# A change to a kernel

A Trainium2 kernel in raw Bass. Each change is traced through the code before it is run; then its result is given, and at the end why.

## The inputs

From the reference program:

~~~python
D_MODEL = 1024
BATCH = 1
SEQ = 512
DEPTH = 2
D_MIX = D_MODEL
DN_HEADS = 4
DN_DK = 128
DN_DV = 128
DN_CONV = 4
DN_CHUNK = 64
DN_WIDTH = DN_HEADS * DN_DV
DN_KEY_WIDTH = DN_HEADS * DN_DK
GLA_HEADS = 4
GLA_DK = 64
GLA_DV = 128
GLA_GATE_RANK = 16
GLA_TAU = 16.0
GLA_CHUNK = 16
GLA_WIDTH = GLA_HEADS * GLA_DV
GLA_KEY_WIDTH = GLA_HEADS * GLA_DK
IN_SIZES = (DN_KEY_WIDTH, DN_KEY_WIDTH, DN_WIDTH,
            DN_WIDTH,
            DN_HEADS, DN_HEADS,
            GLA_KEY_WIDTH, GLA_KEY_WIDTH, GLA_WIDTH,
            GLA_WIDTH,
            GLA_GATE_RANK)
D_IN_PROJ = 3 * 512 + 512 + 4 + 4 + 256 + 256 + 512 + 512 + 16
DEEPNORM_ALPHA = (2.0 * DEPTH) ** 0.25
DEEPNORM_BETA = (8.0 * DEPTH) ** -0.25
NORM_EPS = 1e-6
N_MIXERS = 3
BLOCK = 128
EPS = 1e-6
NEG = -1e30
SB_HEADS = 16
SB_HEAD_DIM = 64
DIL_GROUPS = ((128, 1), (512, 4), (2048, 16))
DIL_HEADS = 8
DIL_HEAD_DIM = 64
N_BUCKETS = 32
BUCKET_MAX_DIST = 2048
MLA_HEADS = 16
MLA_Q_RANK = 384
def setup_inputs(seed=0):
    out = dict(first_inputs(seed))
    for name, value in second_inputs(seed + 1).items():
        if name != "x":
            out[name + "_2"] = value
    return out
def setup_inputs(seed=0):
    import zlib
    import numpy as np
    out = dict(_drawn_inputs(seed))
    spreads = {}
    factors = {'gla_gate_b': 3.691, 'dn_norm_g': 7.785, 'gla_norm_g': 8.0}
    for name, (base, spread) in spreads.items():
        noise = np.random.default_rng([zlib.crc32(name.encode()), seed]).standard_normal(out[name].shape)
        drawn = base * np.exp(spread * noise) if base else spread * noise
        out[name] = __import__('jax').numpy.asarray(drawn.astype(out[name].dtype))
    for name, factor in factors.items():
        out[name] = (out[name] * factor).astype(out[name].dtype)
    return out
~~~

## The kernel

This version passes the check below. Parts that the changes do not touch are left out, as marked.

~~~python
import math
from collections import Counter, namedtuple
from contextlib import ExitStack, contextmanager
import numpy as np
import concourse.bass as bass
from concourse import mybir
F32 = mybir.dt.float32
F32R = mybir.dt.float32r
I32 = mybir.dt.int32
ALU = mybir.AluOpType
ACT = mybir.ActivationFunctionType
AX_X = mybir.AxisListType.X
P = 128
T = 512
D = 1024
KD = D // P
TT = T // P
LAYERS = 2
CHUNK = 2048
NORM_EPS = 1e-6
HEADS = 4
QKV = 12
GLA_SCALE = 64 ** -0.5
GLA_TAU = 16.0
# ... lines 25 to 30 left out
DIL_HEADS = 8
DIL_GROUPS = 3
# ... lines 33 to 39 left out
FF = 2816
KF = FF // P
DOWN_CHUNKS = 16
DOWN_BLOCKS = KF // 2
# ... lines 44 to 48 left out
AT_UP = (AT_STICK_OUT + OUT_CHUNKS, AT_DILATED_OUT + DIL_OUT_CHUNKS)
# ... lines 50 to 52 left out
AT_LOGITS = 32
N_SMALL = AT_LOGITS + 2 * HEADS
N_LAYER = C_SMALL + KD * N_SMALL
C_GAIN, C_FTAP, C_FBIAS = np.cumsum([0, 2 * 4 * KD, 2 * 3 * 2 * KF]).tolist()
N_SECOND = C_FBIAS + 2 * 2 * KF
LEVELS = (1, 2, 4, 8, 16, 32, 64)
K_IDENT, K_ONES, K_INCL, K_NEGTRI, K_NEGONES, K_FLIP, K_LEVEL = [P * n for n in range(7)]
# ... lines 60 to 119 left out
def groups(eng, first, end, total, body):
    if first == 0:
        body(0)
        first = 1
    last = end == total and total > 1
# ... lines 125 to 134 left out
class Stream:
# ... lines 136 to 139 left out
        self.weights, self.base, self.chunks, self.cols = weights, base, chunks, cols
# ... lines 141 to 144 left out
    def load(self, sp, s):
# ... lines 146 to 156 left out
        if self.ahead is not None:
            weights, index, cols = self.ahead
# ... lines 159 to 161 left out
    def input_high(self, act, s, first=0, end=None):
# ... lines 163 to 169 left out
    def input_low(self, dve, s, first=0, end=None):
# ... lines 171 to 174 left out
    def low(self, dve, s, c, u):
# ... lines 176 to 202 left out
    def products(self, pe, s, i, ps, freed=None, per_tile=1):
# ... lines 204 to 212 left out
    def token_products(self, pe, s, i, ps, tokens=None):
# ... lines 214 to 223 left out
def operands(nc, k, inputs, cols=CHUNK):
# ... lines 225 to 231 left out
def hybrid_projections(nc, k, layer, h):
    ps, par = k.ps, h.par
    taps = par[:, C_TAP:C_TAP + 4 * QKV].rearrange("p (w c a) -> p w c a", w=4, a=1)
    n_groups = PROJ_CHUNKS // 2
    with operands(nc, k, KD), ExitStack() as stack, \
# ... lines 237 to 240 left out
        with nc.Block() as block:
# ... lines 242 to 246 left out
            def _(pe):
# ... lines 248 to 256 left out
                logits = slice(AT_LOGITS, N_SMALL)
# ... lines 258 to 331 left out
def delta_gates(nc, k, h, a):
    ps, par, con = k.ps, h.par, k.con
    ones, ident, incl = con[:, K_ONES:K_ONES + P], con[:, K_IDENT:K_IDENT + P], con[:, K_INCL:K_INCL + P]
    q, kk, v = h.qkv[:, 0:4], h.qkv[:, 4:8], h.qkv[:, 8:12]
    with ExitStack() as stack, phase(
# ... lines 337 to 342 left out
        inv = sb("inverse_norm", [P, 2, T])
# ... lines 344 to 351 left out
        last = sb("to_last", [P, 2, HEADS, TT])
# ... lines 353 to 355 left out
        with nc.Block() as block:
            @block.scalar
            def _(act):
# ... lines 359 to 364 left out
                act.activation(b16(3), b16(2), ACT.Exp, scale=-1.0).then_inc(s.gate_act, 1)
                act.wait_ge(s.gate_act, 4)
                act.activation(b16(4), b16(3), ACT.Ln, bias=con[:, K_ONE:K_ONE + 1]).then_inc(s.gate_act, 1)
                for j in range(9):
                    if j < 8:
                        if j >= 2:
                            act.wait_ge(s.square_sum, j - 1)
                        act.activation(sq[:, j % 2], h.qkv[:, j], ACT.Square).then_inc(s.square, 1)
                    if j >= 1:
# ... lines 374 to 377 left out
                        act.activation(inv[:, n % 2], ps[:, 4 + n % 2], ACT.Ln,
                                       bias=con[:, K_EPS:K_EPS + 1]).then_inc(s.inv_ln, 1)
                        act.wait_ge(s.inv_ln, n + 1)
                        if n < HEADS:
                            act.activation(inv[:, n % 2], inv[:, n % 2], ACT.Exp, scale=-0.5,
                                           bias=con[:, K_QLN:K_QLN + 1]).then_inc(s.inv_norm, 1)
                        else:
                            act.activation(inv[:, n % 2], inv[:, n % 2], ACT.Exp, scale=-0.5).then_inc(s.inv_norm, 1)
                for n in range(HEADS):
                    act.wait_ge(s.row, 2 * n + 1)
                    act.activation(erow[:, n], ps[:, (2 * n) % 4], ACT.Exp).then_inc(s.row_exp, 1)
                    act.wait_ge(s.diff, 4 * n + 4)
                    act.activation(decay[:, :, n], decay[:, :, n], ACT.Exp).then_inc(s.decay, 1)
                act.wait_ge(s.last_arg, HEADS)
                act.activation(last[:, 1], last[:, 0], ACT.Exp).then_inc(s.last_exp, 1)
            @block.vector
            def _(dve):
                dtb = par[:, C_DTB:C_DTB + HEADS].unsqueeze(1).to_broadcast([P, TT, HEADS])
                dve.tensor_tensor(b16(1), ba[:, :, HEADS:], dtb, ALU.add).then_inc(s.gate_dve, 1)
                dve.wait_ge(s.gate_act, 1)
                dve.tensor_scalar(b16(5), b16(0), 1.0, None, ALU.add).then_inc(s.gate_dve, 1)
# ... lines 399 to 401 left out
                dve.scalar_tensor_tensor(b16(6), b16(1), 0.0, b16(4), ALU.max, ALU.add).then_inc(s.gate_dve, 1)
                dve.wait_ge(s.gate_dve, 4)
                rate = gt[:, 7, 0:HEADS].unsqueeze(1).to_broadcast([P, TT, HEADS])
                dve.scalar_tensor_tensor(g[:], b16(6), -1.0, rate, ALU.mult, ALU.mult).then_inc(s.g_ready, 1)
                dve.wait_ge(s.gcol_sum, 1)
                dve.tensor_copy(gcol[:], ps[:, 6, 0:16].rearrange("p (t h) -> p t h", t=TT)).then_inc(s.gcol, 1)
                for j in range(8):
                    dve.wait_ge(s.inv_norm, j + 1)
                    dve.tensor_tensor(h.qkv[:, j], h.qkv[:, j], inv[:, j % 2], ALU.mult).then_inc(s.normed, 1)
                dve.wait_ge(s.gcol, 1)
                for n in range(HEADS):
                    row = ps[:, (2 * n) % 4].rearrange("p (t i) -> p t i", t=TT)
                    dve.wait_ge(s.row_exp, n + 1)
                    for t in range(TT):
                        dve.tensor_scalar(decay[:, t, n], row[:, t], gcol[:, t, n:n + 1], 0.0,
                                          ALU.subtract, ALU.min).then_inc(s.diff, 1)
                    dve.tensor_tensor(last[:, 0, n], row[:, :, P - 1], gcol[:, :, n], ALU.subtract).then_inc(s.last_arg, 1)
                    dve.wait_ge(s.row, 2 * n + 2)
                    dve.wait_ge(s.normed, 4 + n + 1)
                    dve.tensor_tensor(kb[:, n], kk[:, n], ps[:, (2 * n + 1) % 4], ALU.mult).then_inc(s.kb, 1)
                    dve.wait_ge(s.kb, n + 1)
                    dve.tensor_tensor(a.kbg[:, n], kb[:, n], erow[:, n], ALU.mult).then_inc(s.scaled, 1)
                for n in range(2 * HEADS):
                    hd = n % HEADS
                    dve.wait_ge(s.turned, n + 1)
                    if n == HEADS:
                        dve.wait_ge(s.last_exp, 1)
                    src = ps[:, 6 + n % 2].rearrange("p (t e) -> p t e", t=TT)
                    col = beta[:, :, hd] if n < HEADS else last[:, 1, hd]
                    dst = a.vb if n < HEADS else a.kdec
                    dve.tensor_tensor(dst[:, :, hd], src, col.unsqueeze(2).to_broadcast([P, TT, P]),
                                      ALU.mult).then_inc(s.turned_read, 1)
                for n in range(2 * TT):
                    t = n % TT
                    dve.wait_ge(s.pair, n + 1)
                    dve.wait_ge(s.masked, HEADS)
                    dst = a.at if n < TT else a.attn
                    dve.tensor_tensor(dst[:, t], ps[:, n % 2].rearrange("p (h i) -> p h i", h=HEADS),
                                      decay[:, t], ALU.mult).then_inc(s.pair_read, 1)
            @block.gpsimd
            def _(pool):
                pool.wait_ge(s.gate_dve, 3)
                pool.wait_ge(s.g_ready, 1)
                for n in range(2 * HEADS):
                    if n >= 2:
                        pool.wait_ge(s.row, n - 1)
                    base, col = (incl, g) if n % 2 == 0 else (ident, beta)
                    pool.tensor_tensor(spread[:, n % 2], base.unsqueeze(1).to_broadcast([P, TT, P]),
                                       col[:, :, n // 2].unsqueeze(2).to_broadcast([P, TT, P]),
                                       ALU.mult).then_inc(s.spread, 1)
                for n in range(HEADS):
                    pool.wait_ge(s.row_exp, n + 1)
                    pool.wait_ge(s.normed, n + 1)
                    pool.tensor_tensor(a.qg[:, n], q[:, n], erow[:, n], ALU.mult).then_inc(s.scaled, 1)
                    pool.tensor_copy(a.elast[:, n], erow[:, n].rearrange("p (t i) -> p t i", t=TT)[:, :, P - 1]) \
                        .then_inc(s.scaled, 1)
                    pool.wait_ge(s.decay, n + 1)
                    pool.affine_select(out=decay[:, :, n], in_=decay[:, :, n], compare_op=ALU.is_ge, fill=0.0, base=0,
                                       pattern=[[0, TT], [1, P]], channel_multiplier=-1).then_inc(s.masked, 1)
            @block.tensor
            def _(pe):
                pe.wait_ge(s.g_ready, 1)
                pe.matmul(ps[:, 6, 0:16], incl, g[:].rearrange("p t h -> p (t h)"), start=True, stop=True) \
                    .then_inc(s.gcol_sum, 1)
                for j in range(8):
                    pe.wait_ge(s.square, j + 1)
                    if j >= 2:
                        pe.wait_ge(s.inv_ln, j - 1)
                    pe.matmul(ps[:, 4 + j % 2], ones, sq[:, j % 2], start=True, stop=True).then_inc(s.square_sum, 1)
                for n in range(2 * HEADS):
                    pe.wait_ge(s.spread, n + 1)
                    if n >= 4:
                        pe.wait_ge(s.kb, (n - 4) // 2 + 1)
                        pe.wait_ge(s.last_arg, (n - 4) // 2 + 1)
                    pe.matmul(ps[:, n % 4], ones, spread[:, n % 2].rearrange("p t i -> p (t i)"),
                              start=True, stop=True).then_inc(s.row, 1)
                pe.wait_ge(s.gcol, 1)
                for n in range(2 * HEADS):
                    src = v if n < HEADS else kk
                    if n >= 2:
                        pe.wait_ge(s.turned_read, n - 1)
                    if n >= HEADS:
                        pe.wait_ge(s.normed, n + 1)
                    for t in range(TT):
                        mm = pe.transpose(ps[:, 6 + n % 2, t * P:(t + 1) * P],
                                          src[:, n % HEADS, t * P:(t + 1) * P], ident)
                    mm.then_inc(s.turned, 1)
                pe.wait_ge(s.kb, HEADS)
                for n in range(2 * TT):
                    cols = slice((n % TT) * P, (n % TT + 1) * P)
                    if n >= 2:
                        pe.wait_ge(s.pair_read, n - 1)
                    for hd in range(HEADS):
                        mm = pe.matmul(ps[:, n % 2, hd * P:(hd + 1) * P], kk[:, hd, cols],
                                       (kb if n < TT else q)[:, hd, cols], start=True, stop=True)
                    mm.then_inc(s.pair, 1)
def solve_and_decay(nc, k, h, a, gla):
    ps, con, par = k.ps, k.con, h.par
# ... lines 500 to 515 stand in the diff
        q, kk = h.gqk[:, 0:2], h.gqk[:, 2:4]
        cq = [v.rearrange("p f (t i) -> p (f t) i", i=P) for v in (bsum, kend)]
        def bank(n):
            return ps[:, n].rearrange("p (h i) -> p h i", h=HEADS)
        def lower(v, n):
# ... lines 521 to 533 stand in the diff
                        pe.wait_ge(s.inv, 4 * n + t - 1)
# ... lines 535 to 591 stand in the diff
                        .then_inc(s.act_step, 1)
                act.wait_ge(s.act_step, 2)
                act.activation(la, lx, ACT.Abs).then_inc(s.act_step, 1)
                act.wait_ge(s.act_step, 3)
# ... lines 596 to 612 stand in the diff
                act.activation(gla.f_last[:], cq[0][:, :, P - 1].rearrange("p (f t) -> p f t", f=2), ACT.Exp) \
                    .then_inc(s.end_exp, 1)
# ... lines 615 to 724 stand in the diff
    with ExitStack() as stack, phase(nc, "zero", "carried", "rest", "solved", "values", "out", "out_copy", "added", "state",
                                     "gla_out", "gla_out_copy", "gla_added", "gla_state", "squared") as s:
        st = stack.enter_context(sbuf(nc, "state", [P, HEADS, P], F32))
        z = stack.enter_context(sbuf(nc, "rest", [P, HEADS, P], F32))
        vn = stack.enter_context(sbuf(nc, "new_values", [P, HEADS, P], F32))
        gst = stack.enter_context(sbuf(nc, "gla_state", [P, HEADS, P], F32))
        def bank(n):
            return ps[:, n].rearrange("p (h i) -> p h i", h=HEADS)
        with nc.Block() as block:
            @block.tensor
            def _(pe):
                def gla_adds(t):
                    for hd in range(HEADS):
                        mm = pe.matmul(bank(4 + 2 * (t % 2))[:, hd], gla.k_end[:, t, hd // 2],
                                       h.gv[:, t, hd * P:(hd + 1) * P], start=True, stop=True)
                    mm.then_inc(s.gla_added, 1)
                def gla_outputs(t, heads, last):
                    cols = slice(t * P, (t + 1) * P)
                    for hd in heads:
                        out = bank(5 + 2 * (t % 2))[:, hd]
                        pe.matmul(out, gst[:, hd], gla.q_sum[:, hd // 2, cols], start=True, stop=False)
                        mm = pe.matmul(out, h.gv[:, t, hd * P:(hd + 1) * P], gla.scores[:, t, 2 * (hd % 2) + hd // 2],
                                       start=False, stop=True)
                    if last:
                        mm.then_inc(s.gla_out, 1)
                pe.wait_ge(s.zero, 2)
                for t in range(TT):
                    cols = slice(t * P, (t + 1) * P)
                    if t >= 1:
                        pe.wait_ge(s.state, 4 * t)
                    for hd in range(HEADS):
                        mm = pe.matmul(bank(0)[:, hd], a.kbg[:, hd, cols], st[:, hd], start=True, stop=True)
                    mm.then_inc(s.carried, 1)
                    gla_adds(t)
                    pe.wait_ge(s.rest, t + 1)
                    for hd in range(HEADS):
                        mm = pe.matmul(bank(1)[:, hd], a.inv_t[:, t, hd], z[:, hd], start=True, stop=True)
# ... lines 762 to 768 left out
                    for hd in range(HEADS):
                        mm = pe.matmul(bank(2)[:, hd], a.kdec[:, t, hd], vn[:, hd], start=True, stop=True)
# ... lines 771 to 773 left out
                    for hd in range(HEADS):
                        pe.matmul(bank(3)[:, hd], st[:, hd], a.qg[:, hd, cols], start=True, stop=False)
                        mm = pe.matmul(bank(3)[:, hd], vn[:, hd], a.attn[:, t, hd], start=False, stop=True)
# ... lines 777 to 779 left out
            def _(dve):
                dve.memset(st[:], 0.0).then_inc(s.zero, 1)
                dve.memset(gst[:], 0.0).then_inc(s.zero, 1)
                for t in range(TT):
                    dve.wait_ge(s.carried, t + 1)
                    dve.tensor_tensor(z[:], a.vb[:, t], bank(0), ALU.subtract).then_inc(s.rest, 1)
                    dve.wait_ge(s.added, t + 1)
                    dve.wait_ge(s.out, t + 1)
                    for hd in range(HEADS):
                        dve.scalar_tensor_tensor(st[:, hd], st[:, hd], a.elast[:, hd, t:t + 1], bank(2)[:, hd],
                                                 ALU.mult, ALU.add).then_inc(s.state, 1)
                    dve.wait_ge(s.gla_added, t + 1)
                    dve.wait_ge(s.gla_out, t + 1)
                    for hd in range(HEADS):
                        rows = slice(64 * (hd % 2), 64 * (hd % 2) + 64)
                        dve.scalar_tensor_tensor(gst[rows, hd], gst[rows, hd], gla.f_last[rows, hd // 2, t:t + 1],
                                                 bank(4 + 2 * (t % 2))[rows, hd], ALU.mult, ALU.add) \
                            .then_inc(s.gla_state, 1)
            @block.scalar
            def _(act):
                for t in range(TT):
# ... lines 801 to 803 left out
                    act.copy(vn[:], bank(1)).then_inc(s.values, 1)
                    act.wait_ge(s.out, t + 1)
                    act.copy(h.qkv[:, 0:HEADS, t * P:(t + 1) * P], bank(3)).then_inc(s.out_copy, 1)
                    act.wait_ge(s.gla_out, t + 1)
                    act.copy(h.qkv[:, HEADS:2 * HEADS, t * P:(t + 1) * P], bank(5 + 2 * (t % 2))) \
                        .then_inc(s.gla_out_copy, 1)
            @block.gpsimd
            def _(pool):
                for t in range(TT):
                    for mixer, copied in enumerate((s.out_copy, s.gla_out_copy)):
                        heads, cols = slice(mixer * HEADS, (mixer + 1) * HEADS), slice(t * P, (t + 1) * P)
                        pool.wait_ge(copied, t + 1)
                        pool.tensor_tensor(squares[:, heads, cols], h.qkv[:, heads, cols], h.qkv[:, heads, cols],
                                           ALU.mult).then_inc(s.squared, 1)
def head_norms(nc, k, h, squares):
    ps, con, par = k.ps, k.con, h.par
    ones, eps = con[:, K_ONES:K_ONES + P], con[:, K_EPS:K_EPS + 1]
    with ExitStack() as stack, phase(nc, "square_sum", "inv_ln", "inv_norm", "gained", "normed") as s:
        inv = stack.enter_context(sbuf(nc, "inverse_norm", [P, 2, T], F32))
        with nc.Block() as block:
# ... lines 824 to 828 left out
            def _(act):
                for j in range(2 * HEADS):
# ... lines 831 to 833 left out
                    act.activation(inv[:, j % 2], ps[:, j], ACT.Ln, bias=eps, scale=1.0 / P).then_inc(s.inv_ln, 1)
                    act.wait_ge(s.inv_ln, j + 1)
                    act.activation(inv[:, j % 2], inv[:, j % 2], ACT.Exp, scale=-0.5).then_inc(s.inv_norm, 1)
            @block.vector
            def _(dve):
                for j in range(2 * HEADS):
                    gain = C_DNG if j < HEADS else C_GLG
                    dve.wait_ge(s.inv_norm, j + 1)
                    dve.scalar_tensor_tensor(h.qkv[:, j], h.qkv[:, j], par[:, gain:gain + 1], inv[:, j % 2],
                                             ALU.mult, ALU.mult).then_inc(s.gained, 1)
            @block.gpsimd
            def _(pool):
                for j in range(2 * HEADS):
                    pool.wait_ge(s.gained, j + 1)
                    pool.tensor_tensor(h.qkv[:, j], h.qkv[:, j], h.z[:, j], ALU.mult).then_inc(s.normed, 1)
# ... lines 849 to 853 left out
def add_squares(eng, s, sq, total):
    for tile in range(1, KD):
# ... lines 856 to 858 left out
        eng.tensor_tensor(total[:], total[:] if tile > 1 else sq[:, 0], sq[:, tile % 3], ALU.add).then_inc(s.added, 1)
def output_product(nc, k, weights, base, source, inputs, chunks, out, ahead, alpha=None):
    ps = k.ps
# ... lines 862 to 864 left out
    with operands(nc, k, inputs), ExitStack() as stack, phase(nc, *GEMM, "square", "added", landed=k.landed) as s:
        sq = stack.enter_context(sbuf(nc, "squares", [P, 3, T], F32)) if alpha is None else None
        st = Stream(k, weights, base, chunks, CHUNK, per, inputs, source, ahead)
        with nc.Block() as block:
# ... lines 869 to 895 left out
            def _(dve):
                st.low(dve, s, 0, 0)
                st.input_low(dve, s)
                for c in range(chunks):
                    if c + 1 < chunks:
                        st.low(dve, s, c + 1, (c + 1) % 2)
                    for n in range(per):
                        tile = per * c + n
                        dve.wait_ge(s.made, tile + 1)
                        src = ps[:, tile % 4]
# ... lines 906 to 921 left out
def layer_norm(nc, k, h):
    ps, con, par, x = k.ps, k.con, h.par, k.x
    ones, eps = con[:, K_ONES:K_ONES + P], con[:, K_EPS:K_EPS + 1]
    with ExitStack() as stack, phase(nc, "total", "mean", "centred", "square", "square_sum", "inv_ln", "inv_norm",
# ... lines 926 to 928 left out
        inv = stack.enter_context(sbuf(nc, "inverse_deviation", [P, T], F32))
# ... lines 930 to 961 left out
def hybrid_layer(nc, k, layer):
    with ExitStack() as stack:
        def sb(name, shape):
            return stack.enter_context(sbuf(nc, name, shape, F32))
        h = named(
            par=sb("layer_parameters", [P, N_LAYER]), w2=sb("gate_w2_sb", [16, 2 * P]),
            qkv=sb("qkv", [P, QKV, T]), z=sb("gates_z", [P, 2 * HEADS, T]), gqk=sb("gla_qk", [P, 4, T]),
# ... lines 969 to 975 left out
        with ExitStack() as inner:
# ... lines 977 to 984 left out
            gla = named(scores=sb2("gla_scores", [P, TT, HEADS, P]), q_sum=sb2("q_sum", [P, 2, T]),
# ... lines 986 to 1010 left out
def rms_norm(nc, k, source, gain, squares, out=None, measure=False, store=None):
    ps, con, x = k.ps, k.con, k.x
    ones, eps = con[:, K_ONES:K_ONES + P], con[:, K_EPS:K_EPS + 1]
    with ExitStack() as stack, phase(nc, "square", "added", "square_sum", "inv_ln", "inv_norm", "scaled", "done",
                                     "done_pool", "new_square", "new_sum", "stored") as s:
        sq = stack.enter_context(sbuf(nc, "squares", [P, 3, T], F32))
        inv = stack.enter_context(sbuf(nc, "inverse_rms", [P, T], F32))
# ... lines 1018 to 1080 left out
        ps = k.ps
# ... lines 1082 to 1122 left out
def stick_attention(nc, k, qk, v, out):
    ps, con = k.ps, k.con
# ... lines 1125 to 1128 left out
    with ExitStack() as stack, phase(nc, "z", "capped", "exp", "log", "softplus", "masked", "later", "sums", "weights",
# ... lines 1130 to 1138 left out
        with nc.Block() as block:
            @block.tensor
            def _(pe):
                def scores(u):
# ... lines 1143 to 1145 left out
                    for y in range(2):
                        rows = slice(64 * y, 64 * y + 64)
# ... lines 1148 to 1150 left out
                def sums(u):
# ... lines 1152 to 1231 left out
            def _(pool):
# ... lines 1233 to 1236 left out
                for u in range(n_units + 1):
                    if u < n_units:
# ... lines 1239 to 1244 left out
                        new, old = later[:, (u + 1) % 2], later[:, u % 2]
# ... lines 1246 to 1256 left out
def feed_forward(nc, k, layer, m, ahead):
    ps, con, x = k.ps, k.con, k.x
# ... lines 1259 to 1269 left out
    def gain(which, j):
        at = C_GAIN + (4 * layer + which) * KD + j
        return k.second[:, at:at + 1]
    with operands(nc, k, KD), ExitStack() as stack, phase(
# ... lines 1274 to 1280 left out
        up = sb("up_scaled", [P, 2, 2, T])
        y = sb("conv", [P, 2, 2, T])
        sq = sb("squares", [P, 3, T])
        inv = sb("inverse_rms", [P, 2, T])
        def load(sp, c):
            sp.wait_ge(s.split, c - 1)
            if c >= chunks:
                weights, index, cols = ahead
                sp.dma_start(raw[:, c % 2, 0:cols], weights[index + c - chunks]).then_inc(k.next_landed[c % 2], 16)
            elif is_up(c):
                at = AT_UP[layer] + c // half_chunks * DOWN_BLOCKS + c % half_chunks
                sp.dma_start(raw[:, c % 2], k.w_stream[at]).then_inc(k.landed[c % 2], 16)
            else:
                at = layer * DOWN_CHUNKS + c // half_chunks * KD + c % half_chunks - DOWN_BLOCKS
                sp.dma_start(raw[:, c % 2, 0:down_cols], k.w_down[at]).then_inc(k.landed[c % 2], 16)
        def high(act, c):
            if c >= chunks:
                return
            cols = CHUNK if is_up(c) else down_cols
# ... lines 1300 to 1303 left out
        def low(dve, c):
            if c >= chunks:
                return
            cols = CHUNK if is_up(c) else down_cols
# ... lines 1308 to 1317 left out
        with nc.Block() as block:
# ... lines 1319 to 1323 left out
            def _(pe):
# ... lines 1325 to 1336 left out
                for step in range(KD + behind):
                    if step < KD:
                        pe.wait_ge(s.in_lo, step + 1)
                    for c in range(2):
                        kk = step - behind * c
# ... lines 1342 to 1348 left out
                for c in range(2, chunks):
                    pe.wait_ge(s.split, c + 1)
                    half, at = c // half_chunks, c % half_chunks
# ... lines 1352 to 1373 left out
            def _(act):
# ... lines 1375 to 1398 left out
                for c in range(chunks):
                    half, at = c // half_chunks, c % half_chunks
# ... lines 1401 to 1432 left out
            def _(dve):
# ... lines 1434 to 1451 left out
                def scale(q, n, yy):
                    dve.wait_ge(s.made, q + 1)
                    if n >= 2:
                        dve.wait_ge(s.tap, 2 * (n - 1))
                    dve.tensor_tensor(up[:, n % 2, yy], ps[:, q % banks], inv[:, 1], ALU.mult).then_inc(s.freed, 1)
# ... lines 1457 to 1468 left out
                for c in range(chunks):
                    half, at = c // half_chunks, c % half_chunks
# ... lines 1471 to 1497 left out
    ps = k.ps
# ... lines 1499 to 1524 left out
def dilated_projections(nc, k, source, q, kk, v):
    n_groups = DIL_CHUNKS // 2
    with operands(nc, k, KD), phase(nc, *GEMM, landed=k.landed) as s:
        st = Stream(k, k.w_stream, AT_DILATED, DIL_CHUNKS, CHUNK, 2, KD, source,
                    (k.w_stream, AT_DILATED_OUT, CHUNK))
        ps = k.ps
# ... lines 1531 to 1535 left out
        with nc.Block() as block:
# ... lines 1537 to 1546 left out
            def _(act):
                st.high(act, s, 0, 0)
                st.input_high(act, s)
                for i in range(6):
                    for u in range(2):
                        st.high(act, s, 2 * i + u + 1, 1 - u)
                        for n in range(2):
                            tile = 4 * i + 2 * u + n
                            src = ps[:, 2 * u + n]
# ... lines 1556 to 1578 left out
    ps, con = k.ps, k.con
    ident = con[:, K_IDENT:K_IDENT + P]
# ... lines 1581 to 1686 left out
def dilated_merge(nc, k, num, top, total, out):
    ps, con = k.ps, k.con
    ident = con[:, K_IDENT:K_IDENT + P]
    G = DIL_GROUPS
    with ExitStack() as stack, phase(nc, "turned", "rows", "step", "exp", "weight", "columns", "column", "scaled",
                                     "features", "merged") as s:
        rows = stack.enter_context(sbuf(nc, "top_and_total", [DIL_HEADS, 2, G, T], F32))
        low = stack.enter_context(sbuf(nc, "least_negative", [DIL_HEADS, T], F32))
# ... lines 1695 to 1819 left out
        rows = stack.enter_context(sbuf(nc, "bias_rows_sb", [DIL_HEADS, DIL_GROUPS, 384], F32))
# ... lines 1821 to 1858 left out
        k.con, k.x, k.raw = sb("constants", [P, N_CONST]), sb("residual", [P, KD, T]), sb("weights_raw", [P, 2, CHUNK])
        k.second = sb("second_parameters", [P, N_SECOND])
        k.ps = stack.enter_context(nc.psum_tensor("psum", [P, 8, T], F32))
# ... lines 1862 to 1889 left out
    at = np.cumsum([0, 1536, 512, 8, 512, 512, 512, 16])
# ... lines 1891 to 1893 left out
        qkv, z, ba, gqk, gv, gz, gr = (w[:, a:b] for a, b in zip(at[:-1], at[1:]))
# ... lines 1895 to 1900 left out
    up = [paired_chunks(w[:, :FF], w[:, FF:]) for w in ffn_w_up_2]
# ... lines 1902 to 1923 left out
~~~

## The check

Each version is built for the chip and then run in the instruction-level simulator with its race detector on. The run must end, and the outputs must be finite and agree with the reference within bounds. A version can fail by a data race, a semaphore race, a deadlock, NaN or inf, wrong values, a read of memory that it has not written, or a refusal by the build. The simulator fills memory that was never written with NaN and refuses most reads of bytes that still belong to an earlier tile.

## Change 1, to the kernel above

~~~diff
--- before.py
+++ after.py
@@ -500,16 +500,20 @@
     ident = con[:, K_IDENT:K_IDENT + P]
     reset = con[:, K_RESET:K_RESET + T]
     n_levels = len(LEVELS)
+    last = n_levels - 1
+    half = P // 2
+    first_step, steps = TT, TT * n_levels
+    n_pairs = TT * (n_levels + 1)
     with ExitStack() as stack, phase(
             nc, "coupling", "left", "left_copy", "both", "inv", "inv_t",
-            "logits", "act_step", "log_f", "sums", "filled", "slot_filled", "apart", "falls", "scaled", "pair", "taken",
-            "end_arg", "end_exp", "k_end", "turned", "turned_read") as s:
+            "zero_left", "zero_both", "logits", "act_step", "log_f", "sums", "filled", "slot_filled", "apart", "falls", "scaled", "pair",
+            "taken", "end_arg", "end_exp", "k_end", "turned", "turned_read") as s:
         x = stack.enter_context(sbuf(nc, "inverse", [P, TT, HEADS, P], F32))
         ct = stack.enter_context(sbuf(nc, "coupling", [P, TT, HEADS, P], F32))
         cx = stack.enter_context(sbuf(nc, "coupled", [P, TT, HEADS, P], F32))
         xt = a.inv_t
         fall, qs, ks = [h.qkv[:, 4 * n:4 * n + 4].rearrange("p (s f) i -> p s f i", s=2) for n in range(3)]
-        kend = h.qkv[:, 0:2]
+        kend = h.qkv[:, 2:4]
         lx = gla.k_end[:].rearrange("p t f d -> p (t f d)").rearrange("p (f i) -> p f i", f=2)
         la = gla.q_sum[:]
         bsum = lx
@@ -521,13 +525,24 @@
             return v.rearrange("p h (b i) -> p (h b) i", i=2 * LEVELS[n])[:, :, 0:LEVELS[n]]
         def upper(v, n):
             return v.rearrange("p h (b i) -> p (h b) i", i=2 * LEVELS[n])[:, :, LEVELS[n]:]
-        def pair_bank(n, t):
-            return 4 + 2 * ((4 * n + t) % 2)
+        def corners():
+            return [slice(half * r, half * r + half) for r in range(2)]
+        def left_bank(t):
+            return bank(t % 2)
+        def both_bank(t, y):
+            return bank(2 + 2 * (t % 2) + y)
+        def pair_of(m):
+            if first_step <= m < first_step + TT:
+                return m - first_step
+            if m >= first_step + 2 * TT and m - 2 * TT < n_pairs:
+                return m - 2 * TT
+            return None
         with nc.Block() as block:
             @block.tensor
             def _(pe):
                 def left(n, t):
-                    pe.wait_ge(s.coupling, 4 * n + t + 1)
+                    if n < last:
+                        pe.wait_ge(s.coupling, 4 * n + t + 1)
                     if n:
                         pe.wait_ge(s.inv, 4 * (n - 1) + t + 1)
                     if 4 * n + t in (2, 3, 4, 5):
@@ -535,57 +550,77 @@
                     elif n:
                         pe.wait_ge(s.left_copy, 4 * (n - 1) + t - 1)
                     for hd in range(HEADS):
-                        mm = pe.matmul(bank(t % 2)[:, hd], ct[:, t, hd], x[:, t, hd] if n else ident, start=True, stop=True)
+                        if n == last:
+                            mm = pe.matmul(left_bank(t)[half:, hd, 0:half], a.at[0:half, t, hd, half:],
+                                           x[0:half, t, hd, 0:half], start=True, stop=True)
+                            continue
+                        for r in corners():
+                            mm = pe.matmul(left_bank(t)[r, hd, r], ct[r, t, hd, r], x[r, t, hd, r] if n else ident[r, r],
+                                           start=True, stop=True)
                     mm.then_inc(s.left, 1)
                 def both(n, t):
                     pe.wait_ge(s.left_copy, 4 * (n - 1) + t + 1)
-                    pe.wait_ge(s.inv, min(4 * n + t, 4 * (n_levels - 1)))
-                    pe.wait_ge(s.inv_t, 4 * n + t)
+                    if 4 * (n - 1) + t < 2:
+                        pe.wait_ge(s.zero_both, 1)
+                    pe.wait_ge(s.inv, min(4 * n + t - 1, 4 * last))
+                    pe.wait_ge(s.inv_t, 4 * n + t - 1)
                     for hd in range(HEADS):
-                        if n < n_levels - 1:
-                            pe.matmul(bank(2)[:, hd], xt[:, t, hd], cx[:, t, hd], start=True, stop=True)
-                    for hd in range(HEADS):
-                        mm = pe.matmul(bank(3)[:, hd], cx[:, t, hd], xt[:, t, hd], start=True, stop=True)
+                        if n == last:
+                            mm = pe.matmul(both_bank(t, 1)[0:half, hd, half:], cx[half:, t, hd, 0:half],
+                                           xt[half:, t, hd, half:], start=True, stop=True)
+                            continue
+                        for r in corners():
+                            pe.matmul(both_bank(t, 0)[r, hd, r], xt[r, t, hd, r], cx[r, t, hd, r], start=True, stop=True)
+                        for r in corners():
+                            mm = pe.matmul(both_bank(t, 1)[r, hd, r], cx[r, t, hd, r], xt[r, t, hd, r],
+                                           start=True, stop=True)
                     mm.then_inc(s.both, 1)
-                def pair(n, t):
+                def pair(j):
+                    n, t = j // TT, j % TT
                     if n:
                         pe.wait_ge(s.scaled, 2 * n)
-                    if 4 * n + t >= 2:
-                        pe.wait_ge(s.taken, 4 * n + t - 1)
-                    if 4 * n + t == 1:
+                    if j:
+                        pe.wait_ge(s.taken, j)
+                    else:
                         pe.wait_ge(s.act_step, 2)
                     cols = slice(t * P, (t + 1) * P)
                     for hd in range(HEADS):
                         rows = slice(64 * (hd % 2), 64 * (hd % 2) + 64)
                         ka, qa = (ks[:, (n - 1) % 2], qs[:, (n - 1) % 2]) if n else (kk, q)
-                        mm = pe.matmul(bank(pair_bank(n, t) + hd % 2)[:, hd // 2], ka[rows, hd // 2, cols],
+                        mm = pe.matmul(bank(6 + hd % 2)[:, hd // 2], ka[rows, hd // 2, cols],
                                        qa[rows, hd // 2, cols], start=True, stop=True)
                     mm.then_inc(s.pair, 1)
                 for f in range(2):
                     mm = pe.matmul(ps[:, 6 + f], h.w2[0:16, f * P:(f + 1) * P], h.small[0:GATE_RANK, :], start=True, stop=True)
                 mm.then_inc(s.logits, 1)
-                for n in range(n_levels):
-                    left(n, 0)
-                    left(n, 1)
-                    pair(n, 0)
-                    left(n, 2)
-                    left(n, 3)
-                    pair(n, 1)
-                    for t in range(TT):
-                        if n:
-                            both(n, t)
-                        if t < 2:
-                            pair(n, t + 2)
+                pe.wait_ge(s.zero_left, 1)
                 for t in range(TT):
-                    pair(n_levels, t)
-                pe.wait_ge(s.k_end, 1)
-                pe.wait_ge(s.taken, 4 * (n_levels + 1))
-                for f in range(2):
-                    for t in range(TT):
-                        mm = pe.transpose(ps[:, 4 + f, t * P:(t + 1) * P], kend[:, f, t * P:(t + 1) * P], ident)
-                    mm.then_inc(s.turned, 1)
+                    left(0, t)
+                for m in range(first_step, 2 * TT + n_pairs):
+                    if m < steps:
+                        left(m // TT, m % TT)
+                    j = pair_of(m)
+                    if j is not None:
+                        pair(j)
+                    if first_step <= m - 2 < steps:
+                        both((m - 2) // TT, (m - 2) % TT)
+                    if j == n_pairs - TT - 1:
+                        pe.wait_ge(s.left_copy, TT * last)
+                        pe.wait_ge(s.k_end, 1)
+                        for f in range(2):
+                            for t in range(TT):
+                                mm = pe.transpose(ps[:, f, t * P:(t + 1) * P], kend[:, f, t * P:(t + 1) * P], ident)
+                            mm.then_inc(s.turned, 1)
             @block.scalar
             def _(act):
+                def falls(n):
+                    act.wait_ge(s.apart, 2 * n + 2)
+                    act.activation(fall[:, n % 2], fall[:, n % 2], ACT.Exp).then_inc(s.falls, 1)
+                def fill(slot):
+                    act.copy(qs[:, slot], q).then_inc(s.slot_filled, 1)
+                    act.copy(ks[:, slot], kk).then_inc(s.slot_filled, 1)
+                zeros = ps[:, 2:6].rearrange("p b i -> p (b i)")
+                act.activation(zeros, con[:, 0:4 * T], ACT.Copy, scale=0.0).then_inc(s.zero_both, 1)
                 act.wait_ge(s.logits, 1)
                 for f in range(2):
                     act.activation(lx[:, f], ps[:, 6 + f], ACT.Identity, bias=par[:, C_GB + f:C_GB + f + 1]) \
@@ -596,17 +631,29 @@
                 act.activation(la, la, ACT.Exp, scale=-1.0).then_inc(s.act_step, 1)
                 act.wait_ge(s.act_step, 4)
                 act.activation(la, la, ACT.Ln, bias=con[:, K_ONE:K_ONE + 1]).then_inc(s.act_step, 1)
-                def falls(n):
-                    act.wait_ge(s.apart, 2 * n + 2)
-                    act.activation(fall[:, n % 2], fall[:, n % 2], ACT.Exp).then_inc(s.falls, 1)
-                falls(0)
-                falls(1)
-                for n in range(1, n_levels):
-                    for t in range(TT):
-                        act.wait_ge(s.left, 4 * n + t + 1)
-                        act.copy(cx[:, t], bank(t % 2)).then_inc(s.left_copy, 1)
-                    if n + 1 < n_levels:
-                        falls(n + 1)
+                fill(0)
+                for m in range(first_step, steps):
+                    n, t = m // TT, m % TT
+                    act.wait_ge(s.left, m + 1)
+                    if n == last:
+                        act.copy(cx[half:, t, :, 0:half], left_bank(t)[half:, :, 0:half]).then_inc(s.left_copy, 1)
+                    else:
+                        act.copy(cx[:, t], left_bank(t)).then_inc(s.left_copy, 1)
+                    if m == 5:
+                        fill(1)
+                    elif m == 9:
+                        falls(0)
+                    elif m == 10:
+                        falls(1)
+                    elif m == 15:
+                        falls(2)
+                    elif m == 16:
+                        falls(3)
+                    elif m == 20:
+                        falls(4)
+                    elif m == 24:
+                        falls(5)
+                falls(6)
                 act.activation(gla.q_sum[:], bsum, ACT.Exp).then_inc(s.end_exp, 1)
                 act.wait_ge(s.end_arg, 1)
                 act.activation(kend, kend, ACT.Exp).then_inc(s.end_exp, 1)
@@ -615,110 +662,119 @@
                 act.wait_ge(s.end_exp, 3)
                 for f in range(2):
                     act.wait_ge(s.turned, f + 1)
-                    act.copy(gla.k_end[:, :, f], ps[:, 4 + f].rearrange("p (t d) -> p t d", t=TT)).then_inc(s.turned_read, 1)
+                    act.copy(gla.k_end[:, :, f], ps[:, f].rearrange("p (t d) -> p t d", t=TT)).then_inc(s.turned_read, 1)
             @block.vector
             def _(dve):
                 def first(t):
                     identity = ident.unsqueeze(1).to_broadcast([P, HEADS, P])
                     dve.wait_ge(s.left, t + 1)
-                    dve.tensor_tensor(x[:, t], identity, bank(t % 2), ALU.subtract).then_inc(s.inv, 1)
+                    dve.tensor_tensor(x[:, t], identity, left_bank(t), ALU.subtract).then_inc(s.inv, 1)
                     dve.tensor_tensor(xt[:, t], identity, ct[:, t], ALU.subtract).then_inc(s.inv_t, 1)
                 def update(n, t):
                     dve.wait_ge(s.both, 4 * (n - 1) + t + 1)
-                    xu = upper(xt[:, t], n)
-                    if n < n_levels - 1:
+                    if n == last:
+                        xu, new = xt[0:half, t, :, half:], both_bank(t, 1)[0:half, :, half:]
+                    else:
                         xl = lower(x[:, t], n)
-                        dve.tensor_tensor(xl, xl, lower(bank(2), n), ALU.subtract).then_inc(s.inv, 1)
-                    dve.tensor_tensor(xu, xu, upper(bank(3), n), ALU.subtract).then_inc(s.inv_t, 1)
-                def take(n, t):
-                    dve.wait_ge(s.pair, 4 * n + t + 1)
+                        dve.tensor_tensor(xl, xl, lower(both_bank(t, 0), n), ALU.subtract).then_inc(s.inv, 1)
+                        xu, new = upper(xt[:, t], n), upper(both_bank(t, 1), n)
+                    dve.tensor_tensor(xu, xu, new, ALU.subtract).then_inc(s.inv_t, 1)
+                def take(j):
+                    n, t = j // TT, j % TT
+                    dve.wait_ge(s.pair, j + 1)
                     if n:
-                        dve.wait_ge(s.taken, 4 * (n - 1) + t + 1)
-                    b = pair_bank(n, t)
-                    if n:
+                        dve.wait_ge(s.taken, j - TT + 1)
                         size = LEVELS[n - 1]
                         dst = gla.scores[:, t].rearrange("p (y f) (b i) -> p y (f b) i", y=2, i=2 * size)[:, :, :, size:]
-                        src = ps[:, b:b + 2, 0:2 * P].rearrange("p y (c i) -> p y c i", i=2 * size)[:, :, :, size:]
+                        src = ps[:, 6:8, 0:2 * P].rearrange("p y (c i) -> p y c i", i=2 * size)[:, :, :, size:]
                         mask = level_mask_of(con, n - 1, 2).bitcast(I32).rearrange("p (c i) -> p c i", i=2 * size)
                         mask = mask[:, :, size:].unsqueeze(1).to_broadcast([P, 2, P // size, size])
                     else:
                         dst = gla.scores[:, t].rearrange("p (y f) i -> p y f i", y=2)
-                        src = ps[:, b:b + 2, 0:2 * P].rearrange("p y (f i) -> p y f i", f=2)
+                        src = ps[:, 6:8, 0:2 * P].rearrange("p y (f i) -> p y f i", f=2)
                         mask = ident.bitcast(I32).unsqueeze(1).unsqueeze(1).to_broadcast([P, 2, 2, P])
                     dve.copy_predicated(dst, mask, src).then_inc(s.taken, 1)
                 def apart(n):
                     size = LEVELS[n]
-                    low, up = (half(bsum, n) for half in (lower, upper))
-                    fl, fu = (half(fall[:, n % 2], n) for half in (lower, upper))
+                    low, up = (part(bsum, n) for part in (lower, upper))
+                    fl, fu = (part(fall[:, n % 2], n) for part in (lower, upper))
                     middle = low[:, :, size - 1:size].to_broadcast([P, T // size, size])
                     if n >= 2:
                         dve.wait_ge(s.scaled, 2 * n - 2)
                     dve.tensor_tensor(fl, middle, low, ALU.subtract).then_inc(s.apart, 1)
                     dve.tensor_tensor(fu, up, middle, ALU.subtract).then_inc(s.apart, 1)
+                dve.memset(ps[:, 0:2], 0.0).then_inc(s.zero_left, 1)
+                for t in range(TT):
+                    first(t)
                 dve.memset(gla.scores[:], 0.0).then_inc(s.filled, 1)
                 dve.wait_ge(s.filled, 1)
-                first(0)
-                first(1)
-                take(0, 0)
-                first(2)
-                first(3)
-                for t in range(1, TT):
-                    take(0, t)
-                dve.wait_ge(s.act_step, 5)
-                dve.scalar_tensor_tensor(lx, lx, 0.0, la, ALU.min, ALU.subtract).then_inc(s.log_f, 1)
-                dve.wait_ge(s.log_f, 1)
-                dve.tensor_scalar(lx, lx, 1.0 / GLA_TAU, None, ALU.mult).then_inc(s.log_f, 1)
-                dve.wait_ge(s.log_f, 2)
-                for f in range(2):
-                    dve.tensor_tensor_scan(bsum[:, f], reset, lx[:, f], 0.0, ALU.mult, ALU.add).then_inc(s.sums, 1)
-                dve.wait_ge(s.sums, 2)
-                apart(0)
-                apart(1)
-                for n in range(1, n_levels):
-                    take(n, 0)
-                    take(n, 1)
-                    for t in range(TT):
-                        update(n, t)
-                        if t < 2:
-                            take(n, t + 2)
-                    if n + 1 < n_levels:
-                        apart(n + 1)
-                dve.wait_ge(s.scaled, 2 * n_levels)
-                dve.tensor_tensor(cq[1], cq[0][:, :, P - 1:P].to_broadcast([P, 8, P]), cq[0],
-                                  ALU.subtract).then_inc(s.end_arg, 1)
-                dve.wait_ge(s.end_exp, 2)
-                dve.tensor_tensor(kend, kend, kk, ALU.mult).then_inc(s.k_end, 1)
-                for t in range(TT):
-                    take(n_levels, t)
+                for m in range(first_step, 2 * TT + n_pairs):
+                    j = pair_of(m)
+                    if j is not None:
+                        take(j)
+                    if first_step <= m - 2 < steps:
+                        update((m - 2) // TT, (m - 2) % TT)
+                    if m == 4:
+                        dve.wait_ge(s.act_step, 5)
+                        dve.scalar_tensor_tensor(lx, lx, 0.0, la, ALU.min, ALU.subtract).then_inc(s.log_f, 1)
+                    elif m == 5:
+                        dve.wait_ge(s.log_f, 1)
+                        dve.tensor_scalar(lx, lx, 1.0 / GLA_TAU, None, ALU.mult).then_inc(s.log_f, 1)
+                    elif m in (6, 7):
+                        dve.wait_ge(s.log_f, 2)
+                        f = m - 6
+                        dve.tensor_tensor_scan(bsum[:, f], reset, lx[:, f], 0.0, ALU.mult, ALU.add).then_inc(s.sums, 1)
+                    elif m == 8:
+                        dve.wait_ge(s.sums, 2)
+                        apart(0)
+                    elif m == 9:
+                        apart(1)
+                    elif m == 14:
+                        apart(2)
+                    elif m == 15:
+                        apart(3)
+                    elif m == 19:
+                        apart(4)
+                    elif m == 23:
+                        apart(5)
+                    elif m == 27:
+                        apart(6)
+                    elif m == 31:
+                        dve.wait_ge(s.scaled, 2 * last)
+                        dve.tensor_tensor(cq[1], cq[0][:, :, P - 1:P].to_broadcast([P, 8, P]), cq[0],
+                                          ALU.subtract).then_inc(s.end_arg, 1)
+                    elif m == 34:
+                        dve.wait_ge(s.end_exp, 2)
+                        dve.tensor_tensor(kend, kend, kk, ALU.mult).then_inc(s.k_end, 1)
                 dve.tensor_tensor(gla.q_sum[:], gla.q_sum[:], q, ALU.mult).then_inc(s.end_arg, 1)
             @block.gpsimd
             def _(pool):
-                def couple(n):
+                def couple(n, t):
                     mask = level_mask_of(con, n).unsqueeze(1).to_broadcast([P, HEADS, P])
-                    for t in range(TT):
-                        if n:
-                            pool.wait_ge(s.left, 4 * (n - 1) + t + 1)
-                            pool.wait_ge(s.inv_t, t + 1)
-                        pool.tensor_tensor(ct[:, t], a.at[:, t], mask, ALU.mult).then_inc(s.coupling, 1)
+                    if n:
+                        pool.wait_ge(s.left, 4 * (n - 1) + t + 1)
+                        pool.wait_ge(s.inv_t, t + 1)
+                    pool.tensor_tensor(ct[:, t], a.at[:, t], mask, ALU.mult).then_inc(s.coupling, 1)
                 def scale(n):
                     slot = n % 2
                     pool.wait_ge(s.falls, n + 1)
+                    pool.wait_ge(s.slot_filled, 2 * slot + 2)
                     if n >= 2:
                         pool.wait_ge(s.pair, 4 * n)
                     pool.tensor_tensor(upper(qs[:, slot], n), upper(q, n), upper(fall[:, slot], n), ALU.mult) \
                         .then_inc(s.scaled, 1)
                     pool.tensor_tensor(lower(ks[:, slot], n), lower(kk, n), lower(fall[:, slot], n), ALU.mult) \
                         .then_inc(s.scaled, 1)
-                couple(0)
-                for slot in range(2):
-                    pool.tensor_copy(qs[:, slot], q).then_inc(s.slot_filled, 1)
-                    pool.tensor_copy(ks[:, slot], kk).then_inc(s.slot_filled, 1)
-                couple(1)
-                pool.wait_ge(s.slot_filled, 4)
-                scale(0)
-                scale(1)
-                for n in range(2, n_levels):
-                    couple(n)
+                for n in range(last):
+                    for t in range(TT):
+                        couple(n, t)
+                        if n == 3 and t == 1:
+                            scale(0)
+                    if n == 3:
+                        scale(1)
+                    elif n == 4:
+                        scale(2)
+                for n in range(3, n_levels):
                     scale(n)
 def scans(nc, k, h, a, gla, squares):
     ps = k.ps
~~~

### Trace

1. Hunks in order.
 - Header: adds `last`=6, `half`=64, `first_step`=4, `steps`=28, `n_pairs`=32, semaphores `zero_left` and `zero_both`; `kend` moves to `h.qkv[:, 2:4]`.
 - Helpers: left products use banks 0-1, both products banks 2-5, pairs banks 6-7; `pair_of` is added.
 - PE: 64x64 corner products, a single off-diagonal product at level 6, one loop over m, transposes into banks 0-1.
 - ACT: zeroes banks 2-5, fills `qs`/`ks`, places `falls` at chosen m, shifts the turned read.
 - DVE: zeroes banks 0-1, runs one schedule over m.
 - Pool: `couple(n, t)` for n<6, no fills, new places for `scale`.

2. Trip counts. m runs 4 to 39. `pair_of` gives 0..3 for m=4..7 and 4..31 for m=12..39, so all 32 pairs occur once, in both PE and DVE. `both` and `update` run for steps 4..27 at m=6..29. `coupling` reaches 24 and is waited only for n<6. `inv` reaches 4+20=24, `inv_t` 28, `left_copy` 24.

3. Are the left banks reused too early? Steps 2..5 wait `s.inv, 4 * n + t - 1`: step 5 needs 4, which means all `first` reads are done. Step 6 needs `left_copy` 1 (step 4, bank 0). Step 8 needs 3 (step 6). Step 27 needs 22 (step 25). Each is the preceding user of that bank.

4. Are the both banks reused too early? Step 6 waits `inv` 5 and `inv_t` 5, set by `update` of step 4. Step 24 waits `inv` 23 and `inv_t` 23, step 22's update. Step 25 waits 24 and 24. Step 27 waits `inv` 24 and `inv_t` 26; step 25 used only the second bank and gives `inv_t` 26. This holds.

5. Do the operands carry finished data? `left(n,t)` waits `inv` 4(n-1)+t+1, so x is at level n-1; that update followed its `both`, so ACT may overwrite `cx[:, t]`. `both` waits `left_copy` for cx, and its `inv_t` bound exceeds the 4(n-1)+t+1 needed for xt. `couple(n,t)` waits for the old ct to be consumed by PE, and by `first` through `inv_t` t+1. Also covered.

6. What fills PSUM outside the corners? Below level 6, `update` and the cx copy read all 128 partitions, outside the corners too. DVE's `memset(ps[:, 0:2], 0.0)` precedes `zero_left`, waited by PE before `left(0, 0)`. ACT's Copy with scale 0.0 writes 4·512=2048 columns over banks 2-5 before `zero_both`, waited at steps 4 and 5. A start matmul clears bits, not data, so zeros outside the written corners survive, as the Trainium skill's PSUM page states. The source `con[:, 0:4 * T]` spans named constants; K_LEVEL is 768, seven masks of at least 128 and 512 reset columns give at least 2176 columns. The lines loading them are left out, but they are constants read elsewhere. The ScalarE operand and a four-bank fp32 output are legal (PSUM free limit 4K).

7. Can two row tiles collide? Corner r=0 is row 0 and partitions 0-63; r=1 is row 64 and partitions 64-127, in the same bank but different quadrants. The Trainium skill's PSUM page measures the fault for different row tiles into one bank × quadrant. At level 6 left uses row 0 into partitions 64-127, where row 64 wrote before; `left_copy` shows step 22's write had completed. Both at level 6 uses row 64 into partitions 0-63; `inv_t` 23 does the same. Pairs keep their row halves in banks 6 and 7.

8. Is level 6 right? `at` is nonzero for i≥j, so its [0:64, 64:] block is the level-6 coupling. Left gives C·X11 on rows 64-127. Both gives [c, i] = sum over k of cx[k, c]·xt[k, i], the transpose of X22·C·X11, subtracted from `xt[0:half, t, :, half:]`. Before that, xt there is I-ct at level 0, hence zero. x is not needed later. The arithmetic agrees.

9. Pairs. Pair 0 waits `act_step` 2, so both logits banks have been read. Pair j waits `taken` j, so the take of j-1 is complete on shared banks 6-7. `scale(n)` waits `pair` 4n, covering level n-1, the last use of slot n%2. `scale` waits `slot_filled` 2·slot+2: 2 and 4, both from ACT in order.

10. Deadlock at early trips. PE m=12 pair 4 needs `scaled` 2: Pool needs `left` 10 (m=9) for couple(3,1), and falls(0) at ACT m=9, fed by DVE apart(0) at m=8. m=16 pair 8 needs scale(1): couple(3,3) needs `left` 12, falls(1) at ACT m=10 needs apart(1) at m=9. left(16) needs coupling 17, after scale(1), also available.

11. Middle and late trips. m=20 needs scale(2): falls(2) at ACT m=15 (apart at DVE m=14, which needs `scaled` 2), `pair` 8 from m=15. m=24 needs scale(3): `pair` 12 from m=19, falls(3) at m=16. DVE m=23 apart(5) needs `scaled` 8, the same. m=27 apart(6) needs `scaled` 10: `pair` 16 from m=23. m=31 needs `scaled` 12: `pair` 20 from m=27, falls(5) at m=24. m=36 needs `scaled` 14: `pair` 24 from m=31, falls(6). No wait points forward.

12. The tail. DVE at m=34 takes pair 26 first, then waits `end_exp` 2, whose `end_arg` came at m=31. PE at m=35 issues pair 27 (needs `taken` 27, given by that take), then waits `k_end`. Thus no cycle.

13. Does moved `kend` overlap live data? It is fall slot 1; scale(5), its last reader, is covered by `scaled` 12, while scale(6) reads slot 0. Transposes into banks 0-1 wait `left_copy` 24, every ACT read. `gla.k_end` aliases bsum; ACT overwrites it after `end_exp` 3 and after `turned`, which follows DVE's m=31 read.

14. Same-engine dependencies on DVE: the scan waits `log_f` 2, apart(0) waits `sums` 2, takes wait `taken` j-3, `filled` is kept. `half` as an int is not shadowed, since `apart` uses `part`.

15. Forecast: nothing traced fails. The riskiest new access is the read of both banks around corner products; `pe.wait_ge(s.zero_both, 1)` closes it. Remaining doubt lies in the ScalarE Copy with scale 0.0 and in corner row tiles sharing a bank.

Verdict before the run: it passes the check (chance of passing: 83 in 100).

### Result

The version passed the check. It also gave the right result on a Trainium2 chip.

## Why change 1 passed

A near version failed with a semaphore race:

~~~text
SemaphoreRace: PE (I-1490) waits for semaphore $153 zeroed_5 >= 1, which can be met by Activation (I-2382) (incremented it to 1) and also by DVE (I-2469) (incremented it to 2): on hardware the wait may pass after either.
~~~

From that version to this one:

~~~diff
--- before.py
+++ after.py
@@ -507,5 +507,5 @@
     with ExitStack() as stack, phase(
             nc, "coupling", "left", "left_copy", "both", "inv", "inv_t",
-            "zeroed", "logits", "act_step", "log_f", "sums", "filled", "slot_filled", "apart", "falls", "scaled", "pair",
+            "zero_left", "zero_both", "logits", "act_step", "log_f", "sums", "filled", "slot_filled", "apart", "falls", "scaled", "pair",
             "taken", "end_arg", "end_exp", "k_end", "turned", "turned_read") as s:
         x = stack.enter_context(sbuf(nc, "inverse", [P, TT, HEADS, P], F32))
@@ -562,5 +562,5 @@
                     pe.wait_ge(s.left_copy, 4 * (n - 1) + t + 1)
                     if 4 * (n - 1) + t < 2:
-                        pe.wait_ge(s.zeroed, 2)
+                        pe.wait_ge(s.zero_both, 1)
                     pe.wait_ge(s.inv, min(4 * n + t - 1, 4 * last))
                     pe.wait_ge(s.inv_t, 4 * n + t - 1)
@@ -594,5 +594,5 @@
                     mm = pe.matmul(ps[:, 6 + f], h.w2[0:16, f * P:(f + 1) * P], h.small[0:GATE_RANK, :], start=True, stop=True)
                 mm.then_inc(s.logits, 1)
-                pe.wait_ge(s.zeroed, 1)
+                pe.wait_ge(s.zero_left, 1)
                 for t in range(TT):
                     left(0, t)
@@ -621,5 +621,5 @@
                     act.copy(ks[:, slot], kk).then_inc(s.slot_filled, 1)
                 zeros = ps[:, 2:6].rearrange("p b i -> p (b i)")
-                act.activation(zeros, con[:, 0:4 * T], ACT.Copy, scale=0.0).then_inc(s.zeroed, 1)
+                act.activation(zeros, con[:, 0:4 * T], ACT.Copy, scale=0.0).then_inc(s.zero_both, 1)
                 act.wait_ge(s.logits, 1)
                 for f in range(2):
@@ -704,5 +704,5 @@
                     dve.tensor_tensor(fl, middle, low, ALU.subtract).then_inc(s.apart, 1)
                     dve.tensor_tensor(fu, up, middle, ALU.subtract).then_inc(s.apart, 1)
-                dve.memset(ps[:, 0:2], 0.0).then_inc(s.zeroed, 1)
+                dve.memset(ps[:, 0:2], 0.0).then_inc(s.zero_left, 1)
                 for t in range(TT):
                     first(t)
@@ -773,5 +773,7 @@
                     if n == 3:
                         scale(1)
-                for n in range(2, n_levels):
+                    elif n == 4:
+                        scale(2)
+                for n in range(3, n_levels):
                     scale(n)
 def scans(nc, k, h, a, gla, squares):
~~~

The passing version holds because each zeroing has its own semaphore. DVE runs `dve.memset(ps[:, 0:2], 0.0).then_inc(s.zero_left, 1)`, and PE runs `pe.wait_ge(s.zero_left, 1)` before `left(0, 0)`. ACT's zeroing of banks 2-5 raises only `zero_both`, which PE awaits at steps 4 and 5.

In the near version both engines raised `zeroed`, and PE waited for 1 before its left products. The message names the pair: Activation (I-2382) incremented it to 1 and DVE (I-2469) to 2, so `zeroed_5 >= 1` could pass after either. If ACT came first, PE could write banks 0-1 before the memset landed, and the memset could then overwrite products. That consequence is not run separately; the checker stopped at the semaphore. The later wait for 2 was sound, since it needs both increments. The diff also moves `scale(2)` up to just after `couple(4, 3)`; that line neither raises nor awaits `zeroed`, and the message does not concern it.

The deciding rule comes from the message: a wait must not be satisfiable by different engines' increments that nothing orders when only one of them is the event needed. The zeros in banks 0-1 matter because `first` and the `cx` copies below level 6 read the whole bank while the products fill only corners. The PSUM page says a first matmul clears bits, not data.

The trace in hindsight. The forecast was right. Step 6 decided it: it ties each zeroing to its own semaphore and PE wait. The recount agrees: pairs 0..31 over m=4..39, `inv` 24, `inv_t` 28, `left_copy` 24, `scaled` 12 before `kend` is reused, and take 26 giving `taken` 27.

The trace checked the source of a semaphore's increments for `slot_filled`, in step 9 ("both from ACT in order"), and for the two zeroings, in step 6; it did not list the engines that raise every semaphore, which is the check that finds the near version's fault; step 15 named `zero_both` rather than `zero_left` as the closing line. Step 6's sum of at least 2176 constant columns, and their loading, rest on left-out lines. The chip run settles both doubts of step 15, the ScalarE Copy with scale 0.0 and the corner row tiles sharing a bank in different quadrants, for this kernel.

To carry over. When a change splits the initialisation of PSUM banks between two engines, list every engine that raises each semaphore, and check that a wait below the full sum cannot be met by the wrong engine's increment.
